# A change to a kernel

A Trainium2 kernel in raw Bass. Each change is traced through the code before it is run; then its result is given, and at the end why.

## The inputs

From the reference program:

~~~python
D_MODEL = 1024
BATCH = 1
SEQ = 1024
DEPTH = 1
GRID_W = 64
CTX_LEN = 256
N_BRANCH = 4
CONF_D = 512
CONF_K = 31
SSD_D = 768
SSD_HEADS = 12
SSD_HEAD_DIM = 64
SSD_GROUPS = 4
SSD_HPG = SSD_HEADS // SSD_GROUPS
SSD_STATE = 128
SSD_CONV_K = 3
SSD_CHUNK = 128
SSD_BC = SSD_GROUPS * SSD_STATE
SSD_XBC = SSD_D + 2 * SSD_BC
SSD_PROJ = SSD_D + SSD_XBC + 2 * SSD_HEADS
HY_D = 512
HY_ORDER = 2
HY_SHORT_K = 3
HY_EMB = 33
HY_BANDS = (HY_EMB - 1) // 2
HY_HID = 64
HY_N_FILT = HY_ORDER * 2 * HY_D
HY_MIN_DECAY = math.log(1e-2) / 1.5
HY_MAX_DECAY = math.log(1e-2) / 0.3
SC_D = 512
SC_K = 3
OFF_A = 0
OFF_B = OFF_A + 2 * CONF_D
OFF_C = OFF_B + SSD_PROJ
OFF_D = OFF_C + 3 * HY_D
OFF_G = OFF_D + 3 * SC_D
PROJ_TOTAL = OFF_G + N_BRANCH * D_MODEL
MOE_GROUPS = 4
MOE_EPG = 8
MOE_EXPERTS = MOE_GROUPS * MOE_EPG
MOE_TOP_K = 2
MOE_FF = 512
MOE_BLOCK = 128
DN_ALPHA = (2 * DEPTH) ** 0.25
DN_BETA = (8 * DEPTH) ** -0.25
LN_EPS = 1e-5
F32 = jnp.float32
~~~

The reference program's inputs, by name, type and shape:

~~~text
x: float32 [1, 1024, 1024]
c: float32 [1, 1024]
ctx: float32 [1, 256, 1024]
c_ctx: float32 [1024]
w_mod: float32 [1, 1024, 6144]
b_mod: float32 [1, 6144]
ln_g: float32 [1, 2, 1024]
ln_b: float32 [1, 2, 1024]
w_in: float32 [1, 1024, 10776]
conf_dw_w: float32 [1, 31, 512]
conf_dw_b: float32 [1, 512]
conf_ln_g: float32 [1, 512]
conf_ln_b: float32 [1, 512]
ssd_conv_w: float32 [1, 3, 1792]
ssd_conv_b: float32 [1, 1792]
ssd_a_log: float32 [1, 2, 12]
ssd_dt_bias: float32 [1, 2, 12]
ssd_d: float32 [1, 12]
ssd_norm_g: float32 [1, 768]
hy_short_w: float32 [1, 3, 1536]
hy_short_b: float32 [1, 1536]
hy_w1: float32 [1, 33, 64]
hy_b1: float32 [1, 64]
hy_w2: float32 [1, 64, 64]
hy_b2: float32 [1, 64]
hy_freq: float32 [1, 2, 64]
hy_w3: float32 [1, 64, 2048]
hy_bias: float32 [1, 2, 512]
sc_conv_w: float32 [1, 3, 512]
w_branch_a: float32 [1, 512, 1024]
w_branch_b: float32 [1, 768, 1024]
w_branch_c: float32 [1, 512, 1024]
w_branch_d: float32 [1, 512, 1024]
w_out: float32 [1, 1024, 1024]
rt_group_w: float32 [1, 1024, 4]
rt_group_b: float32 [1, 4]
rt_expert_w: float32 [1, 1024, 32]
rt_expert_b: float32 [1, 32]
ex_w_gate: float32 [1, 32, 1024, 512]
ex_w_up: float32 [1, 32, 1024, 512]
ex_w_down: float32 [1, 32, 512, 1024]
~~~

## The kernel

This version passes the check below. Parts that the changes do not touch are left out, as marked.

~~~python
import math
from dataclasses import dataclass
from contextlib import ExitStack, contextmanager
import numpy as np
import concourse.bass as bass
from concourse import mybir
F32 = mybir.dt.float32
F32R = mybir.dt.float32r
I32 = mybir.dt.int32
ALU = mybir.AluOpType
ACT = mybir.ActivationFunctionType
AX = mybir.AxisListType
P = 128
D = 1024
T = 1024
KT = D // P
TT = T // P
CTX = 256
GRID_W = 64
CONF_D = 512
CONF_K = 31
SSD_D = 768
HEADS = 12
# ... lines 24 to 26 left out
CHUNKS = T // P
# ... lines 28 to 31 left out
HY_HID = 64
SC_D = 512
MOE_GROUPS = 4
MOE_EPG = 8
EXPERTS = MOE_GROUPS * MOE_EPG
FF = 512
ALPHA = 2.0 ** 0.25
EPS = 1e-5
EXTRA = (2 * T - 1) // P + 1
SLOTS = EXPERTS + EXTRA
RING = 4
HALVES = ((0, 512), (512, 1024))
RADIX = 4
ORDER = np.concatenate([np.arange(r, T, RADIX) for r in range(RADIX)])
PER_R = TT // RADIX
KTILES = T // RADIX // P
CH_HALVES = 2
# ... lines 49 to 64 left out
    for step in CONV_STEPS:
# ... lines 66 to 72 left out
BIG = 1e30
# ... lines 74 to 104 left out
ROW_AT, N_ROWS = places(ROWS)
# ... lines 106 to 146 left out
    for step in CONV_STEPS:
# ... lines 148 to 154 left out
    kt, n = w.shape[0] // P, w.shape[1] // P
# ... lines 156 to 162 left out
        self.eng, self.sem, self.start, self.steps = eng, sem, 0, 0
    def step(self, ins):
        ins.then_inc(self.sem, 1)
        self.steps += 1
        return ins
    def wait(self):
        self.eng.wait_ge(self.sem, self.start + self.steps)
    @contextmanager
    def turns(self, i, turns, per):
        before, steps = self.start, self.steps
        self.start, self.steps = before + steps + i * per, 0
        yield
        assert self.steps == per, (self.steps, per)
        self.start, self.steps = before + steps + turns * per, 0
# ... lines 177 to 197 left out
        base, self.items = self.items, self.items + n
# ... lines 199 to 206 left out
        base, count, source, regular = self.segments[n]
# ... lines 208 to 238 left out
        sb = self.resident(ctx)
# ... lines 240 to 245 left out
        self.ones = sb("ones", [P, P])
# ... lines 247 to 249 left out
        self.ps = ctx.enter_context(nc.psum_tensor("ps", [P, 8, 512], F32))
# ... lines 251 to 255 left out
    def const(self, name, i=0, n=None):
        at, end = CONST_AT[name]
        return self.consts[:, at + i:end if n is None else at + i + n]
# ... lines 259 to 265 left out
            def sb(n, shape, dt=F32):
                return ctx.enter_context(nc.sbuf_tensor(f"{name}_{n}", shape, dt))
            def sem(n):
                s = nc.alloc_semaphore(f"{name}_{n}")
                sems.append(s)
                return s
# ... lines 272 to 274 left out
    def split_product(self, slot, upper, x_rest, x_upper, out, cols, kt=KT, ready=None):
        lo, hi = cols
# ... lines 277 to 290 left out
    def product(self, slot, rhs, out, cols, kt=KT):
# ... lines 292 to 297 left out
        sb = k.resident(ctx)
# ... lines 299 to 303 left out
    nc, a, ring, ps = k.nc, k.a, k.ring, k.ps
# ... lines 305 to 324 left out
        base = ring.claim(EARLY)
# ... lines 326 to 392 left out
                def modulated(pair):
                    act.wait_ge(ring.freed, ring.done(base + 2 * pair + 1))
                    nc.scalar.copy(mod_rows[:, 2 * pair * P:2 * (pair + 1) * P],
                                   ps[0:2, 6 + pair % 2, 0:2 * P]).then_inc(mod_read, 1)
# ... lines 397 to 475 left out
    nc, a, ring, ps = k.nc, k.a, k.ring, k.ps
# ... lines 477 to 481 left out
        bias_in, x_in, modulated, u_cast, u_split = (sem(x) for x in ("bias_in", "x_in", "modulated", "u_cast", "u_split"))
# ... lines 483 to 487 left out
        base = ring.claim(len(units))
# ... lines 489 to 607 left out
    for name, (lo, hi) in COL_AT.items():
# ... lines 609 to 612 left out
    rows = np.concatenate([ssd_dt_bias[0].ravel(), ssd_a_log[0].ravel(), ssd_d[0], hy_bias[0].ravel(),
                           rt_group_b[0], rt_expert_b[0], ln_g[0, 0], ln_b[0, 0], ln_g[0, 1], ln_b[0, 1],
                           b_mod[0, 2 * D:]])[None, :]
# ... lines 616 to 662 left out
    nc, a, ring, ps = k.nc, k.a, k.ring, k.ps
    n = 3 * HY_D // P
    base = ring.claim(n)
# ... lines 666 to 758 left out
        sb = k.resident(ctx)
# ... lines 760 to 765 left out
    nc, a, ring, ps = k.nc, k.a, k.ring, k.ps
# ... lines 767 to 770 left out
    base = ring.claim(full)
    width, ctx_at = T + CTX + 2, T + 2
# ... lines 773 to 788 left out
        step, log_decay, log_step, to_end, cum = (sb(x, [P, n, 2, HEADS]) for x in (
            "step", "log_decay", "log_step", "to_end", "cum"))
# ... lines 791 to 815 left out
        def wide(row):
            return row[:, :].unsqueeze(1).broadcast_to([P, n, H2])
# ... lines 818 to 1068 left out
def stage_scan(k, dt, merged):
    nc, a, ps = k.nc, k.a, k.ps
    half, PAIR = SSD_D // 2, 2 * P
    FIRST, DEEP = 11, 4
    with k.stage("scan") as (sb, sem):
# ... lines 1074 to 1076 left out
        rows = sb("rows", [P, 2, HEADS * P], F32R)
        eye, ones = sb("eye", [P, P], F32R), sb("ones", [P, P], F32R)
# ... lines 1079 to 1099 left out
        SEG = (0, 1, 7)
        def chunk(n):
            return CHUNKS - 1 - n
        def at(name, c, d, lo=0, hi=HEADS):
            return dt[name][:, c, d, lo:hi]
        def per_head(v, width=HD):
# ... lines 1106 to 1118 left out
        with nc.Block() as block:
# ... lines 1120 to 1275 left out
            def _(v):
# ... lines 1277 to 1301 left out
                def mix(n, q):
                    mine = grow_f[:, n % 2, 6 * q:6 * q + 6, :]
# ... lines 1304 to 1352 left out
def merge_part(k, name, sem, upper, y_upper, gates, prod, yT, yT_rest, kt, merged, norm=None, late=None, kept=0):
    nc, ring, ps, a = k.nc, k.ring, k.ps, k.a
    first, gated_tiles = prod is None, KT - kept
    base = ring.claim(KT + gated_tiles)
# ... lines 1357 to 1360 left out
    if norm is not None:
        y_tok, z_tok, y_out, z, gated, ss = norm
        z_in, gate_done, squared, mean_ready, root, normed, turned, out_ready = (sem(f"{name}_{x}") for x in (
# ... lines 1364 to 1383 left out
    def pool_program(pool):
# ... lines 1385 to 1392 left out
        if late is not None:
            pool.wait_ge(late_zero, 1)
            lo, hi = ROW_AT["b_late"]
# ... lines 1396 to 1449 left out
    def scalar_program(act, taken):
        def evacuate(c):
            act.wait_ge(turned, c + 1)
            for m in range(y_chan):
                ins = nc.scalar.activation(y_out[:, m, c * P:(c + 1) * P],
# ... lines 1455 to 1475 left out
        ch = chain[0]
        for part in range(2):
# ... lines 1478 to 1489 left out
    def vector_program(v, y_done, ahead):
        ch = chain[0]
# ... lines 1492 to 1506 left out
        def merge(i):
# ... lines 1508 to 1512 left out
            mine = merged[:, i, :]
# ... lines 1514 to 1625 left out
def stage_long_conv(k, q_tok, q_rest, y_cT, work, work_rest):
    nc, a, ring, ps = k.nc, k.a, k.ring, k.ps
    base = ring.claim(CONV_ITEMS)
# ... lines 1629 to 1633 left out
    with k.stage("lc") as (sb, sem):
# ... lines 1635 to 1656 left out
        with nc.Block() as block:
# ... lines 1658 to 1661 left out
            def _(pool):
                def keep(n):
                    lo, hi = HALVES[n % 2]
# ... lines 1665 to 1676 left out
            def _(pe):
# ... lines 1678 to 1697 left out
                def back(o, h, kt):
                    part = o * CH_HALVES + h
# ... lines 1700 to 1714 left out
                def gate_half(g, h):
# ... lines 1716 to 1722 left out
                    lo, hi = HALVES[h]
# ... lines 1724 to 1781 left out
            def _(v):
# ... lines 1783 to 1837 left out
                def gate(o, h):
                    for r in range(RADIX):
                        tiles = slice(r * PER_R, (r + 1) * PER_R)
# ... lines 1841 to 1858 left out
def conformer_part(k, sem, upper, y_aT, y_dT, room):
    nc, ring, ps = k.nc, k.ring, k.ps
    tiles = CONF_D // P
    rows = T // GRID_W
    centre = CONF_K // 2
    conf_items, items = 2 * tiles, 5 * tiles
    base = ring.claim(conf_items)
# ... lines 1866 to 1871 left out
    var_ready, root, scaled, silu_done = sem("var_ready"), sem("root"), sem("scaled"), sem("silu_done")
# ... lines 1873 to 1951 left out
    def vector_program(v, ahead):
        ch = Chain(v, dve)
        tt = nc.vector.tensor_tensor
# ... lines 1955 to 1958 left out
        def taps(t, first, end):
            acc = y_aT[:, t, :]
            for n in range(first, end):
# ... lines 1962 to 1969 left out
                lo, hi = max(0, -s) * GRID_W, (rows - max(0, s)) * GRID_W
                ch.wait()
                ins = nc.vector.scalar_tensor_tensor(
# ... lines 1973 to 2040 left out
        ch.wait()
        for t in range(tiles):
            tt(y_aT[:, t, :], y_aT[:, t, :], total, ALU.subtract).then_inc(centred, 1)
# ... lines 2044 to 2054 left out
        nc.vector.tensor_scalar(rstd, banks(6), 1.0 / CONF_D, EPS, ALU.mult, ALU.add).then_inc(var_ready, 1)
        v.wait_ge(root, 1)
        ch.step(nc.vector.reciprocal(rstd, rstd))
        ch.wait()
        v.wait_ge(squared, tiles)
# ... lines 2060 to 2064 left out
    def free_program(pe, q):
        sem, count = ((cg_ready, tiles), (xv_read, tiles), (bg_read, tiles), (var_ready, 1))[q]
        pe.wait_ge(sem, count)
    def done_program(v):
        v.wait_ge(silu_done, tiles)
    def taken_program(act):
        act.wait_ge(bg_read, tiles)
    return Part(lambda pool: None, tensor_program, scalar_program, vector_program, first_program, free_program,
                done_program, taken_program)
class LayerNorm:
    def __init__(self, k, sb, sem, g_row, b_row):
        self.k, self.g, self.b = k, g_row, b_row
        self.stats, self.mv = sb("ln_stats", [P, 2, 6]), sb("ln_mv", [P, 2])
        self.var, self.root = sem("ln_var"), sem("ln_root")
    def scalar(self, act, n):
        act.wait_ge(self.var, n + 1)
        self.k.nc.scalar.activation(self.mv[:, 1:2], self.mv[:, 1:2], ACT.Sqrt).then_inc(self.root, 1)
    def vector(self, v, ch, s, n, out, last_sem):
        nc = self.k.nc
        stt = nc.vector.scalar_tensor_tensor
        for h, (lo, hi) in enumerate(HALVES):
            ch.step(nc.vector.bn_stats(self.stats[:, h, :], s[:, lo:hi]))
        ch.wait()
        ch.step(nc.vector.bn_aggr(self.mv[:, :], self.stats[:, :, :]))
        ch.wait()
        nc.vector.tensor_scalar(self.mv[:, 1:2], self.mv[:, 1:2], EPS, None, ALU.add).then_inc(self.var, 1)
        ch.step(stt(out=s, in0=s, scalar=self.mv[:, 0:1], in1=self.g, op0=ALU.subtract, op1=ALU.mult))
        v.wait_ge(self.root, n + 1)
# ... lines 2093 to 2098 stand in the diff
    at, views = 0, {}
    for name, shape in shapes.items():
        n = math.prod(shape)
        v = flat[:, at:at + n]
        axes = "abc"[:len(shape)]
        if len(shape) > 1:
            v = v.rearrange(f"p ({' '.join(axes)}) -> p {' '.join(axes)}", **dict(zip(axes[1:], shape[1:])))
        views[name] = v
        at += n
    assert at <= flat.shape[1], (at, flat.shape)
    return views
def tail_stages(k, merged, merged_rest, rows):
    with ExitStack() as ctx:
        sb = k.resident(ctx)
# ... lines 2113 to 2117 left out
def stage_experts(k, rows, weights, plan, merged, merged_rest, early_in):
    nc, a, ps = k.nc, k.a, k.ps
    u = k.uT
    E, G = EXPERTS, MOE_GROUPS
# ... lines 2122 to 2127 stand in the diff
        w_out = u_raw[:, :, :].rearrange("p b (k n) -> p (b k) n", n=D)
        w_lo = u_rest[:, :, :].rearrange("p b (k n) -> p (b k) n", n=D)
        w_up = k.uT_upper
        w_rt, rt_b = sb("w_rt", [P, KT, 36]), sb("rt_b", [P, 36])
        ln_rows = sb("ln_rows", [P, 2, D])
        ln_at = nc.sbuf_base - 4 * 2 * D
        ln_g, ln_b = ln_rows[:, 0, :], ln_rows[:, 1, :]
        xh = sb("xh", [P, 4, D])
        xh_at = nc.sbuf_base - 4 * 4 * D
        x_res, h1 = xh[:, 0:2, :], xh[:, 2:4, :]
        su = sb("su", [P, 2, D])
        su_at = nc.sbuf_base - 4 * 2 * D
        s, u_chan = su[:, 0, :], su[:, 1, :].rearrange("p (k n) -> p k n", n=P)
        logits = sb("logits", [P, TT, 36])
        ln = LayerNorm(k, sb, sem, ln_g, ln_b)
# ... lines 2143 to 2148 stand in the diff
        hid = placed(nc, "ex_hid", [P, FF], F32, ln_at + 12 * FF)
        ids_f, gather_f = sb("ids_f", [P, SLOTS]), sb("gather_f", [P, SLOTS])
# ... lines 2151 to 2171 stand in the diff
        upper = [k.ring.rest[:, 2 * n:2 * n + 2, :].rearrange("p r n -> p (r n)") for n in range(2)]
        upper += [more[:, n, :] for n in range(2)]
# ... lines 2174 to 2181 left out
        mix_read, x_used, h_ready, h_out = sem("mix_read"), sem("x_used"), sem("h_ready"), [sem("h_out0"), sem("h_out1")]
        u_ready, u_turned, u_chan_ready, logit_mm, logit_ready = (sem(n) for n in (
            "u_ready", "u_turned", "u_chan_ready", "logit_mm", "logit_ready"))
        u_out = sem("u_out")
# ... lines 2186 to 2191 stand in the diff
        x_mm, x_cast, x_ready = sem("x_mm"), sem("x_cast"), sem("x_ready")
        g_ready, hid_ready = sem("g_ready"), sem("hid_ready")
# ... lines 2194 to 2215 left out
        with nc.Block() as block:
            @block.sync
            def _(sp):
# ... lines 2219 to 2222 left out
                for dst, src in small:
                    sp.dma_start(dst, src).then_inc(small_in, 16)
# ... lines 2225 to 2229 left out
                for b in range(2):
                    for m, name in enumerate(("ex_g", "ex_u", "ex_d")):
                        sp.dma_start(raw[m][:, b, :], item(a[name], b)).then_inc(w_in[m][b], 16)
                def load_block(i, b, e):
# ... lines 2234 to 2240 stand in the diff
                with sp.Fori(1, EXPERTS // 2) as j:
                    for b in range(2):
                        load_block(j * 2 + b, b, j * 2 + b)
                def extra(i, b, j):
                    e = sp.value_load(plan[0:1, bass.ds(i - EXPERTS, 1)], min_val=0, max_val=EXPERTS - 1)
                    load_block(i, b, e)
                extra_blocks(sp, extra)
# ... lines 2248 to 2257 stand in the diff
                pool.wait_ge(ids_ready, 2)
                def gather(i):
# ... lines 2260 to 2284 left out
            def _(pe):
# ... lines 2286 to 2291 left out
                def project(t):
# ... lines 2293 to 2295 left out
                    for kt in range(KT):
# ... lines 2297 to 2299 left out
                        for h, (lo, hi) in enumerate(HALVES):
                            bank = ps[:, 2 * (t % 2) + h, :]
                            nc.tensor.matmul(bank, up, w_up[:, kt, lo:hi], start=(kt == 0), stop=False)
                            nc.tensor.matmul(bank, lo_part, w_up[:, kt, lo:hi], start=False, stop=False)
                            mm = nc.tensor.matmul(bank, up, w_lo[:, kt, lo:hi], start=False, stop=(kt == KT - 1))
                    mm.then_inc(mix_mm, 1)
# ... lines 2306 to 2322 stand in the diff
                    if t == 1:
                        pe.wait_ge(rows_ready, 4)
                        pe.wait_ge(small_in, 64)
                    if t < TT:
                        project(t)
                    if t >= 2:
# ... lines 2329 to 2342 stand in the diff
                pe.sem_inc(x_mm, 1)
# ... lines 2344 to 2397 left out
            def _(act):
                def mod_row(part):
                    act.wait_ge(rows_mm, part + 1)
                    nc.scalar.activation(rows[:, part, :], ps[:, 2 * part:2 * part + 2, :].rearrange("p b n -> p (b n)"),
                                         ACT.Identity, bias=1.0 if part == 2 else 0.0).then_inc(rows_ready, 1)
                def cast_w_out(kt):
                    act.wait_ge(w_out_in[kt], 16)
                    nc.scalar.copy(w_up[:, kt, :], w_out[:, kt, :]).then_inc(w_cast, 1)
                def cast_merged(t):
                    if t >= RING:
                        act.wait_ge(mix_mm, t - RING + 1)
                    nc.scalar.copy(m_up[:, t % RING, :, :], merged[:, :, t * P:(t + 1) * P]).then_inc(m_cast, 1)
# ... lines 2410 to 2421 left out
                for t in range(TT):
# ... lines 2423 to 2433 stand in the diff
                    nc.scalar.copy(slot(m, b), chunk(raw, m, b)).then_inc(cast, 1)
                def cast_first(m):
                    act.wait_ge(w_in[m // 2][0], 16)
                    nc.scalar.copy(slot(m, 0), chunk(raw, m, 0)).then_inc(cast, 1)
# ... lines 2438 to 2444 stand in the diff
                for b in range(2):
# ... lines 2446 to 2448 left out
                def y_take(i):
# ... lines 2450 to 2452 left out
                    nc.scalar.copy(y, ps[:, 5:7, :].rearrange("p b n -> p (b n)")).then_inc(y_ready, 1)
                def body(i, b, j):
                    act.wait_ge(x_mm, i + 2)
                    nc.scalar.copy(x_up, ps[:, 2:4, :].rearrange("p b (k n) -> p (b k) n", n=P)).then_inc(x_cast, 1)
# ... lines 2457 to 2475 left out
            def _(v):
                ch = Chain(v, dve)
                def rest_w_out(kt):
                    v.wait_ge(w_cast, kt + 1)
                    nc.vector.tensor_tensor(w_lo[:, kt, :], w_out[:, kt, :], w_up[:, kt, :].bitcast(F32),
                                            ALU.subtract).then_inc(w_split, 1)
                def rest_merged(t):
                    v.wait_ge(m_cast, t + 1)
                    cols = slice(t * P, (t + 1) * P)
                    nc.vector.tensor_tensor(merged_rest[:, :, cols], merged[:, :, cols], m_up[:, t % RING, :, :].bitcast(F32),
                                            ALU.subtract).then_inc(m_split, 1)
# ... lines 2487 to 2489 left out
                for t in range(1, RING):
# ... lines 2491 to 2508 stand in the diff
                    v.wait_ge(x_res_in[b], 16 * (t // 2 + 1))
                    nc.vector.scalar_tensor_tensor(out=s, in0=x_res[:, b, :], scalar=ALPHA, in1=s,
                                                   op0=ALU.mult, op1=ALU.add).then_inc(x_used, 1)
# ... lines 2512 to 2593 stand in the diff
                do(ts(place_i[:, 0, :], place_i[:, 0, :], P - 1, None, ALU.bitwise_and))
                do(nc.vector.tensor_copy(at_f, place_i[:, :, :]))
                def hot_at(rows_of, width):
                    return rows_of.unsqueeze(2).broadcast_to([P, 2 * TT, width])
                def index(width):
                    return iota[:, 0:width].unsqueeze(1).broadcast_to([P, 2 * TT, width])
# ... lines 2600 to 2606 stand in the diff
                do(ts(gather_f[:, :], ps[:, 7, 0:SLOTS], float(T), -float(T), ALU.is_gt, ALU.mult))
                do(tt(gather_f[:, :], gather_f[:, :], ids_f[:, :], ALU.add))
                nc.vector.tensor_copy(gather_at[:, :], gather_f[:, :]).then_inc(ids_ready, 1)
                nc.vector.tensor_copy(scatter_at[:, :], ids_f[:, :]).then_inc(ids_ready, 1)
                do(tt(owner[0:1, :, :], ends[0:1, :].unsqueeze(1).broadcast_to([1, EXTRA, E]),
                      iota[0:1, 0:EXTRA].unsqueeze(2).broadcast_to([1, EXTRA, E]), ALU.is_le))
                do(reduce(owner_e[0:1, :], owner[0:1, :, :], AX.X, ALU.add))
# ... lines 2614 to 2619 stand in the diff
                do(tt(weights[:, 0, :], top, g_prob, ALU.mult))
                do(tt(weights[:, 1, :], weights[:, 0, :], which, ALU.mult))
# ... lines 2622 to 2628 left out
                def body(i, b, j):
                    v.wait_ge(x_cast, i + 1)
                    nc.vector.tensor_tensor(x_lo, ps[:, 2:4, :].rearrange("p b (k n) -> p (b k) n", n=P),
                                            x_up.bitcast(F32), ALU.subtract).then_inc(x_ready, 1)
# ... lines 2633 to 2637 left out
                    for h, bank in enumerate((0, 4)):
                        v.wait_ge(hid_cast, i * 2 + (h + 1))
                        part = slice(2 * h, 2 * h + 2)
                        nc.vector.tensor_tensor(hid_lo[:, part, :], ps[:, bank, 0:QF].rearrange("p (f n) -> p f n", n=P),
                                                hid_up[:, part, :].bitcast(F32), ALU.subtract).then_inc(hidc_ready, 1)
                fixed_blocks(v, body)
                extra_blocks(v, body)
def stage_combine(k, rows, weights, merged, early_in):
    nc, a, ps = k.nc, k.a, k.ps
    with k.stage("cb") as (sb, sem):
        y, h1 = (sb("y0", [P, TT, D]), k.spare), merged[:, :, :]
        ln_g, ln_b = k.uT[:, 5, :], k.uT[:, 6, :]
# ... lines 2650 to 2655 left out
        diag_set, mixed, mix_read, summed, act_own, spread_in, var_ready, root, inverse, scaled, ready = (sem(n) for n in (
# ... lines 2657 to 2660 left out
        with nc.Block() as block:
            @block.sync
            def _(sp):
                for t in range(TT):
                    for r in range(2):
                        sp.dma_start(y[r][:, t, :], a["y_rows"][r * T + t * P:r * T + (t + 1) * P, :]).then_inc(y_in[t], 16)
                    sp.dma_start(h1[:, t, :], a["h1"][t]).then_inc(h_in[t], 16)
# ... lines 2668 to 2685 left out
            def _(act):
# ... lines 2687 to 2690 left out
                for t in range(TT):
# ... lines 2692 to 2699 left out
                    nc.scalar.activation(rstd[:, t:t + 1], spread[:, t:t + 1], ACT.Sqrt).then_inc(root, 1)
            @block.vector
            def _(v):
                stt = nc.vector.scalar_tensor_tensor
# ... lines 2704 to 2746 left out
    for step, at in STEP_AT.items():
# ... lines 2748 to 2764 left out
def build_program(nc, a):
# ... lines 2766 to 2768 left out
    with ExitStack() as ctx:
# ... lines 2770 to 2774 left out
        with ExitStack() as branches:
# ... lines 2776 to 2779 left out
            rows = stage_mixers(k, y_cT, y_cT_rest, merged)
# ... lines 2781 to 2794 left out
~~~

## The check

Each version is built for the chip and then run in the instruction-level simulator with its race detector on. The run must end, and the outputs must be finite and agree with the reference within bounds. A version can fail by a data race, a semaphore race, a deadlock, NaN or inf, wrong values, a read of memory that it has not written, or a refusal by the build. The simulator fills memory that was never written with NaN and refuses most reads of bytes that still belong to an earlier tile.

## Change 1, to the kernel above

~~~diff
--- before.py
+++ after.py
@@ -2093,6 +2093,23 @@
         ch.step(nc.vector.reciprocal(self.mv[:, 1:2], self.mv[:, 1:2]))
         ch.wait()
         stt(out=out, in0=s, scalar=self.mv[:, 1:2], in1=self.b, op0=ALU.mult, op1=ALU.add).then_inc(last_sem, 1)
+    def modulated(self, v, ch, s, n, u, u_g, u_b, u_sem, out, last_sem):
+        nc = self.k.nc
+        stt = nc.vector.scalar_tensor_tensor
+        for h, (lo, hi) in enumerate(HALVES):
+            ch.step(nc.vector.bn_stats(self.stats[:, h, :], s[:, lo:hi]))
+        ch.wait()
+        ch.step(nc.vector.bn_aggr(self.mv[:, :], self.stats[:, :, :]))
+        ch.wait()
+        nc.vector.tensor_scalar(self.mv[:, 1:2], self.mv[:, 1:2], EPS, None, ALU.add).then_inc(self.var, 1)
+        ch.step(stt(out=u, in0=s, scalar=self.mv[:, 0:1], in1=u_g, op0=ALU.subtract, op1=ALU.mult))
+        v.wait_ge(self.root, n + 1)
+        ch.step(nc.vector.reciprocal(self.mv[:, 1:2], self.mv[:, 1:2]))
+        ch.wait()
+        stt(out=u, in0=u, scalar=self.mv[:, 1:2], in1=u_b, op0=ALU.mult, op1=ALU.add).then_inc(u_sem, 1)
+        ch.step(stt(out=s, in0=s, scalar=self.mv[:, 0:1], in1=self.g, op0=ALU.subtract, op1=ALU.mult))
+        ch.wait()
+        stt(out=out, in0=s, scalar=self.mv[:, 1:2], in1=self.b, op0=ALU.mult, op1=ALU.add).then_inc(last_sem, 1)
 def placed(nc, name, shape, dtype, offset):
     return nc.alloc_sbuf_tensor_at(name, shape, dtype, offset=offset)
 def carve(flat, shapes):
@@ -2122,6 +2139,7 @@
     HALF = KT * FF // 2
     QF = FF // 2
     CH, SLOT_N, AHEAD = 6, 4, 16
+    BATCH_N, QUARTERS = 4, 4
     with k.stage("ex") as (sb, sem):
         u_raw = sb("u_raw", [P, 2, KT * FF])
         u_rest = twin(nc, "ex_u_raw", [P, 2, KT * FF])
@@ -2143,6 +2161,7 @@
         more = placed(nc, "ex_upper", [P, 2, HALF], F32R, xh_at)
         in_block = placed(nc, "ex_in_block", [P, 2 * TT, P], F32R, su_at)
         of_block = sb("of_block", [P, 2 * TT, SLOTS], F32R)
+        of_block_at = nc.sbuf_base - 4 * 2 * TT * SLOTS
         hid_up = placed(nc, "ex_hid_up", [P, FF // P, P], F32R, ln_at)
         hid_lo = placed(nc, "ex_hid_lo", [P, FF // P, P], F32R, ln_at + 4 * FF)
         act_g = placed(nc, "ex_act_g", [P, FF], F32, ln_at + 8 * FF)
@@ -2151,21 +2170,27 @@
         none = sb("none", [P, SLOTS])
         gather_at, scatter_at = sb("gather_at", [P, SLOTS], I32), sb("scatter_at", [P, SLOTS], I32)
         place_i = sb("place_i", [P, 2, 2 * TT], I32)
+        picks = sb("picks", [P, 1000])
+        chosen_at = placed(nc, "ex_chosen_at", [P, 3 * TT * E], F32, of_block_at)
+        rt = carve(picks[:, :], {
+            "own": [BATCH_N, E], "miss": [BATCH_N, E], "cand": [BATCH_N, E], "before": [TT, E], "top": [TT],
+            "miss_g": [BATCH_N, G], "cand_g": [BATCH_N, G], "group": [BATCH_N], "best": [2, TT], "steps": [TT - 1],
+        })
+        own, miss, cand, before, top = (rt[n] for n in ("own", "miss", "cand", "before", "top"))
+        miss_g, cand_g, group, best, steps = (rt[n] for n in ("miss_g", "cand_g", "group", "best", "steps"))
+        rt = carve(chosen_at[:, :], {"hot": [2, TT, E], "chosen": [TT, E]})
+        hot, chosen = rt["hot"], rt["chosen"]
         rt = carve(rows[:, 0:3, :].rearrange("p r d -> p (r d)"), {
-            "own": [TT, E], "miss": [TT, E], "cand": [TT, E], "hot": [2, TT, E], "chosen": [TT, E],
-            "before": [TT, E], "place": [TT, E], "top": [TT], "miss_g": [TT, G], "cand_g": [TT, G],
-            "group": [TT], "g_exp": [TT, G], "g_prob": [TT], "best": [2, TT], "which": [TT], "every": [E],
-            "count": [E], "extra": [E], "scan": [2, E], "shift": [E], "dest": [2, TT], "at_f": [2, 2 * TT],
-            "owner": [EXTRA, E], "owner_e": [EXTRA],
+            "cand_w": [TT, E], "place": [TT, E], "g_exp": [TT, G], "g_prob": [TT], "which": [TT], "every": [E],
+            "count": [E], "over": [E, TT - 1], "extra": [2, E + E // 2], "shift": [E], "dest": [2, TT],
+            "at_f": [2, 2 * TT], "owner": [EXTRA, E], "owner_e": [EXTRA],
         })
-        own, miss, cand, hot, chosen, before, place = (rt[n] for n in (
-            "own", "miss", "cand", "hot", "chosen", "before", "place"))
-        top, miss_g, cand_g, group, g_exp, g_prob = (rt[n] for n in (
-            "top", "miss_g", "cand_g", "group", "g_exp", "g_prob"))
-        best, which, every, count, extra, scan, shift = (rt[n] for n in (
-            "best", "which", "every", "count", "extra", "scan", "shift"))
+        cand_w, place, g_exp, g_prob = (rt[n] for n in ("cand_w", "place", "g_exp", "g_prob"))
+        which, every, count, over, extra, shift = (rt[n] for n in (
+            "which", "every", "count", "over", "extra", "shift"))
         dest, at_f, owner, owner_e = rt["dest"], rt["at_f"], rt["owner"], rt["owner_e"]
         iota = k.const("iota")
+        u_g, u_b = rows[:, 2, :], rows[:, 1, :]
         flat = "p (b r) t -> p b (r t)"
         raw = (k.spare[:, :, :].rearrange(flat, b=2), u_raw, merged[:, :, :].rearrange(flat, b=2))
         rest = (k.uT_upper[:, :, :].rearrange(flat, b=2), u_rest, merged_rest[:, :, :].rearrange(flat, b=2))
@@ -2186,6 +2211,7 @@
         g_exp_in, g_exp_ready, d_ready, d_exp_ready, rank_in, rank_mm = (sem(n) for n in (
             "g_exp_in", "g_exp_ready", "d_ready", "d_exp_ready", "rank_in", "rank_mm"))
         hot_ready, ids_mm, ids_ready, plan_ready = (sem(n) for n in ("hot_ready", "ids_mm", "ids_ready", "plan_ready"))
+        before_ready, count_mm = sem("before_ready"), sem("count_mm")
         w_in = [[sem(f"{n}_in{b}") for b in range(2)] for n in "gud"]
         x_in = [sem("x_in0"), sem("x_in1")]
         cast, whole, used = sem("cast"), sem("whole"), sem("used")
@@ -2234,7 +2260,7 @@
                     for m, name in enumerate(("ex_g", "ex_u", "ex_d")):
                         sp.wait_ge(used, i * CH + (AHEAD - 2 * CH + 2 * m + 2))
                         sp.dma_start(raw[m][:, b, :], item(a[name], e)).then_inc(w_in[m][b], 16)
-                sp.wait_ge(u_turned, TT)
+                sp.wait_ge(u_turned, 2 * TT)
                 sp.wait_ge(u_out, 16 * TT)
                 sp.dma_start(k.uT[:, 5, :], k.row("ln_g2")).then_inc(early_in, 16)
                 sp.dma_start(k.uT[:, 6, :], k.row("ln_b2")).then_inc(early_in, 16)
@@ -2248,10 +2274,10 @@
             @block.gpsimd
             def _(pool):
                 for t in range(TT):
+                    pool.wait_ge(u_ready, t + 1)
+                    pool.dma_start(a["u_tok"][t * P:(t + 1) * P, :], u[:, t, :]).then_inc(u_out, 16)
                     pool.wait_ge(h_ready, t + 1)
                     pool.dma_start(a["h1"][t], h1[:, t % 2, :]).then_inc(h_out[t % 2], 16)
-                    pool.wait_ge(u_ready, t + 1)
-                    pool.dma_start(a["u_tok"][t * P:(t + 1) * P, :], u[:, t, :]).then_inc(u_out, 16)
                 for b in range(2):
                     pool.wait_ge(h_out[b], 16 * TT // 2)
                 pool.wait_ge(u_out, 16 * TT)
@@ -2306,17 +2332,19 @@
                 def turn(t):
                     pe.wait_ge(u_ready, t + 1)
                     if t:
-                        pe.wait_ge(u_chan_ready, t)
+                        pe.wait_ge(u_chan_ready, 2 * t)
                     for kt in range(KT):
                         mm = nc.tensor.transpose(ps[:, 4 + kt // 4, (kt % 4) * P:(kt % 4 + 1) * P],
                                                  u[:, t, kt * P:(kt + 1) * P], k.const("ident"))
-                    mm.then_inc(u_turned, 1)
+                        if kt % 4 == 3:
+                            mm.then_inc(u_turned, 1)
                 def route(t):
-                    pe.wait_ge(u_chan_ready, t + 1)
-                    if t:
-                        pe.wait_ge(logit_ready, t)
+                    if t >= 2:
+                        pe.wait_ge(logit_ready, t - 1)
                     for kt in range(KT):
-                        mm = nc.tensor.matmul(ps[:, 6, 0:36], u_chan[:, kt, :], w_rt[:, kt, :],
+                        if kt % 4 == 0:
+                            pe.wait_ge(u_chan_ready, 2 * t + kt // 4 + 1)
+                        mm = nc.tensor.matmul(ps[:, 6 + t % 2, 0:36], u_chan[:, kt, :], w_rt[:, kt, :],
                                               start=(kt == 0), stop=(kt == KT - 1))
                     mm.then_inc(logit_mm, 1)
                 for t in range(TT + 2):
@@ -2329,14 +2357,20 @@
                         route(t - 2)
                     if 1 <= t <= TT:
                         turn(t - 1)
+                def ranks(lo, hi):
+                    where = ps[:, 0, lo * E:hi * E]
+                    nc.tensor.matmul(where, k.ones[:, :], before[:, lo:hi, :].rearrange("p t e -> p (t e)"),
+                                     start=True, stop=False)
+                    return nc.tensor.matmul(where, k.const("before"), chosen[:, lo:hi, :].rearrange("p t e -> p (t e)"),
+                                            start=False, stop=True)
+                pe.wait_ge(before_ready, TT)
+                ranks(0, TT - 1)
                 pe.wait_ge(rank_in, 1)
-                rows_of = "p t e -> p (t e)"
-                nc.tensor.matmul(ps[:, 0, 0:TT * E], k.ones[:, :], before.rearrange(rows_of), start=True, stop=False)
-                nc.tensor.matmul(ps[:, 0, 0:TT * E], k.const("before"), chosen.rearrange(rows_of),
-                                 start=False, stop=True)
-                nc.tensor.matmul(ps[:, 1, 0:E], k.ones[:, :], every, start=True, stop=True).then_inc(rank_mm, 1)
-                pe.wait_ge(hot_ready, 2)
+                nc.tensor.matmul(ps[:, 1, 0:E], k.ones[:, :], every, start=True, stop=True).then_inc(count_mm, 1)
+                ranks(TT - 1, TT).then_inc(rank_mm, 1)
                 for n in range(2 * TT):
+                    if n % QUARTERS == 0:
+                        pe.wait_ge(hot_ready, 1 + n // QUARTERS + 1)
                     mm = nc.tensor.matmul(ps[:, 7, 0:SLOTS], in_block[:, n, :], of_block[:, n, :],
                                           start=(n == 0), stop=(n == 2 * TT - 1))
                 mm.then_inc(ids_mm, 1)
@@ -2423,11 +2457,12 @@
                     if t + RING - 1 < TT and t:
                         cast_merged(t + RING - 1)
                     ln.scalar(act, t)
-                    act.wait_ge(u_turned, t + 1)
-                    if t:
-                        act.wait_ge(logit_mm, t)
-                    nc.scalar.copy(u_chan, ps[:, 4:6, :].rearrange("p b (k n) -> p (b k) n", n=P)
-                                   ).then_inc(u_chan_ready, 1)
+                    for h in range(2):
+                        act.wait_ge(u_turned, 2 * t + h + 1)
+                        if t and h == 0:
+                            act.wait_ge(logit_mm, t)
+                        nc.scalar.copy(u_chan[:, 4 * h:4 * h + 4, :], ps[:, 4 + h, :].rearrange("p (k n) -> p k n", n=P)
+                                       ).then_inc(u_chan_ready, 1)
                 def cast_chunk(i, b, j, m):
                     act.wait_ge(w_in[m // 2][b], j * 16 + 16)
                     act.wait_ge(used, i * CH + (m + AHEAD - SLOT_N + 1))
@@ -2438,7 +2473,7 @@
                 cast_first(0)
                 cast_first(1)
                 act.wait_ge(g_exp_in, 1)
-                nc.scalar.activation(g_exp, cand_g, ACT.Exp).then_inc(g_exp_ready, 1)
+                nc.scalar.activation(g_exp, g_exp, ACT.Exp).then_inc(g_exp_ready, 1)
                 act.wait_ge(d_ready, 1)
                 nc.scalar.activation(which, which, ACT.Exp).then_inc(d_exp_ready, 1)
                 nc.scalar.preload_act_table(ACT.Silu)
@@ -2491,18 +2526,65 @@
                     rest_merged(t)
                 v.wait_ge(small_in, 64)
                 v.wait_ge(rows_ready, 4)
+                tt, ts, stt = nc.vector.tensor_tensor, nc.vector.tensor_scalar, nc.vector.scalar_tensor_tensor
+                reduce = nc.vector.tensor_reduce
+                def do(ins):
+                    ch.step(ins)
+                    ch.wait()
+                ch.step(tt(s, ln_b, rows[:, 2, :], ALU.mult))
+                ch.step(tt(u_g, ln_g, rows[:, 2, :], ALU.mult))
+                ch.step(ts(steps, iota[:, 1:TT], float(P), None, ALU.mult))
+                ch.wait()
+                do(tt(u_b, s, u_b, ALU.add))
                 def rest_chunk(i, b, m):
                     v.wait_ge(cast, i * CH + (m + 1))
                     nc.vector.tensor_tensor(chunk(rest, m, b), chunk(raw, m, b), slot(m, b).bitcast(F32),
                                             ALU.subtract).then_inc(whole, 1)
                 def take_logits(t):
                     v.wait_ge(logit_mm, t + 1)
-                    nc.vector.tensor_tensor(logits[:, t, :], ps[:, 6, 0:36], rt_b[:, :], ALU.add).then_inc(logit_ready, 1)
+                    nc.vector.tensor_tensor(logits[:, t, :], ps[:, 6 + t % 2, 0:36], rt_b[:, :],
+                                            ALU.add).then_inc(logit_ready, 1)
+                def pick(lo, hi):
+                    n = hi - lo
+                    def to_tiles(row, width):
+                        return row.unsqueeze(1).broadcast_to([P, n, width])
+                    def wide(w, width):
+                        return w.unsqueeze(2).broadcast_to([P, n, width])
+                    tiles, part = slice(lo, hi), slice(0, n)
+                    g = logits[:, tiles, 0:G]
+                    v.wait_ge(logit_ready, hi)
+                    do(reduce(top[:, tiles], g, AX.X, ALU.max))
+                    do(tt(miss_g[:, part, :], g, wide(top[:, tiles], G), ALU.is_lt))
+                    do(stt(out=cand_g[:, part, :], in0=miss_g[:, part, :], scalar=100.0,
+                           in1=to_tiles(iota[:, 0:G], G), op0=ALU.mult, op1=ALU.add))
+                    do(reduce(group[:, part], cand_g[:, part, :], AX.X, ALU.min))
+                    do(tt(miss_g[:, part, :], to_tiles(iota[:, 0:G], G), wide(group[:, part], G), ALU.not_equal))
+                    do(ts(miss_g[:, part, :], miss_g[:, part, :], -BIG, None, ALU.mult))
+                    for q in range(n):
+                        ch.step(tt(own[:, q, :].rearrange("p (g e) -> p g e", g=G),
+                                   logits[:, lo + q, G:G + E].rearrange("p (g e) -> p g e", g=G),
+                                   miss_g[:, q, :].unsqueeze(2).broadcast_to([P, G, MOE_EPG]), ALU.add))
+                    ch.wait()
+                    for r in range(2):
+                        do(reduce(best[:, r, tiles], own[:, part, :], AX.X, ALU.max))
+                        do(tt(miss[:, part, :], own[:, part, :], wide(best[:, r, tiles], E), ALU.is_lt))
+                        do(stt(out=cand[:, part, :], in0=miss[:, part, :], scalar=100.0,
+                               in1=to_tiles(iota[:, 0:E], E), op0=ALU.mult, op1=ALU.add))
+                        do(reduce(group[:, part], cand[:, part, :], AX.X, ALU.min))
+                        do(tt(hot[:, r, tiles, :], to_tiles(iota[:, 0:E], E), wide(group[:, part], E), ALU.is_equal))
+                        if r == 0:
+                            do(stt(out=own[:, part, :], in0=hot[:, 0, tiles, :], scalar=-3 * BIG, in1=own[:, part, :],
+                                   op0=ALU.mult, op1=ALU.add))
+                    do(tt(chosen[:, tiles, :], hot[:, 0, tiles, :], hot[:, 1, tiles, :], ALU.add))
+                def sum_before(lo, hi):
+                    for t in range(lo, hi):
+                        v.wait_ge(before_ready, t)
+                        tt(before[:, t, :], before[:, t - 1, :], chosen[:, t - 1, :], ALU.add).then_inc(before_ready, 1)
                 for t in range(TT):
                     b = t % 2
                     v.wait_ge(mix_mm, t + 1)
                     if t:
-                        v.wait_ge(u_ready, t)
+                        v.wait_ge(h_ready, t)
                     nc.vector.tensor_tensor(s, ps[:, 2 * b:2 * b + 2, :].rearrange("p b n -> p (b n)"),
                                             rows[:, 0, :], ALU.mult).then_inc(mix_read, 1)
                     v.wait_ge(mix_read, t + 1)
@@ -2512,82 +2594,54 @@
                     v.wait_ge(x_used, t + 1)
                     if t >= 2:
                         v.wait_ge(h_out[b], 16 * (t // 2))
-                    ln.vector(v, ch, s, t, h1[:, b, :], h_ready)
-                    v.wait_ge(h_ready, t + 1)
-                    ch.step(nc.vector.tensor_tensor(s, h1[:, b, :], rows[:, 2, :], ALU.mult))
-                    ch.wait()
-                    nc.vector.tensor_tensor(u[:, t, :], s, rows[:, 1, :], ALU.add).then_inc(u_ready, 1)
+                    ln.modulated(v, ch, s, t, u[:, t, :], u_g, u_b, u_ready, h1[:, b, :], h_ready)
                     if 1 <= t and t + RING - 1 < TT:
                         rest_merged(t + RING - 1)
                     if t >= 2:
                         take_logits(t - 2)
+                    if t == BATCH_N + 1:
+                        pick(0, BATCH_N)
+                        nc.vector.memset(before[:, 0, :], 0.0).then_inc(before_ready, 1)
+                        sum_before(1, BATCH_N + 1)
                 take_logits(TT - 2)
+                pick(BATCH_N, TT - 1)
+                sum_before(BATCH_N + 1, TT)
                 take_logits(TT - 1)
-                v.wait_ge(logit_ready, TT)
-                def do(ins):
-                    ch.step(ins)
-                    ch.wait()
+                pick(TT - 1, TT)
+                v.wait_ge(h_ready, TT)
+                v.wait_ge(before_ready, TT)
+                tt(every, before[:, TT - 1, :], chosen[:, TT - 1, :], ALU.add).then_inc(rank_in, 1)
                 def to_tiles(row, width):
                     return row.unsqueeze(1).broadcast_to([P, TT, width])
                 def wide(w, width):
                     return w.unsqueeze(2).broadcast_to([P, TT, width])
-                tt, ts, stt = nc.vector.tensor_tensor, nc.vector.tensor_scalar, nc.vector.scalar_tensor_tensor
-                reduce = nc.vector.tensor_reduce
-                g = logits[:, :, 0:G]
-                do(reduce(top, g, AX.X, ALU.max))
-                do(tt(miss_g, g, wide(top, G), ALU.is_lt))
-                tt(cand_g, g, wide(top, G), ALU.subtract).then_inc(g_exp_in, 1)
-                v.wait_ge(g_exp_ready, 1)
-                do(reduce(g_prob, g_exp, AX.X, ALU.add))
-                do(nc.vector.reciprocal(g_prob, g_prob))
-                do(stt(out=cand_g, in0=miss_g, scalar=100.0, in1=to_tiles(iota[:, 0:G], G),
-                       op0=ALU.mult, op1=ALU.add))
-                do(reduce(group, cand_g, AX.X, ALU.min))
-                do(tt(miss_g, to_tiles(iota[:, 0:G], G), wide(group, G), ALU.not_equal))
-                do(ts(miss_g, miss_g, -BIG, None, ALU.mult))
-                for t in range(TT):
-                    ch.step(tt(own[:, t, :].rearrange("p (g e) -> p g e", g=G),
-                               logits[:, t, G:G + E].rearrange("p (g e) -> p g e", g=G),
-                               miss_g[:, t, :].unsqueeze(2).broadcast_to([P, G, MOE_EPG]), ALU.add))
+                tt(which, best[:, 1, :], best[:, 0, :], ALU.subtract).then_inc(d_ready, 1)
+                tt(g_exp, logits[:, :, 0:G], wide(top, G), ALU.subtract).then_inc(g_exp_in, 1)
+                for n in range(2):
+                    ch.step(nc.vector.memset(extra[:, n, 0:E // 2], 0.0))
+                v.wait_ge(count_mm, 1)
+                do(nc.vector.tensor_copy(count, ps[:, 1, 0:E]))
+                do(tt(over, count.unsqueeze(2).broadcast_to([P, E, TT - 1]),
+                      steps.unsqueeze(1).broadcast_to([P, E, TT - 1]), ALU.is_gt))
+                base = E // 2
+                do(reduce(extra[:, 1, base:], over, AX.X, ALU.add))
+                ch.step(ts(shift, extra[:, 1, base:], -1.0, float(E - 1), ALU.mult, ALU.add))
                 ch.wait()
-                for r in range(2):
-                    do(reduce(best[:, r, :], own, AX.X, ALU.max))
-                    do(tt(miss, own, wide(best[:, r, :], E), ALU.is_lt))
-                    do(stt(out=cand, in0=miss, scalar=100.0, in1=to_tiles(iota[:, 0:E], E),
-                           op0=ALU.mult, op1=ALU.add))
-                    do(reduce(group, cand, AX.X, ALU.min))
-                    do(tt(hot[:, r, :, :], to_tiles(iota[:, 0:E], E), wide(group, E), ALU.is_equal))
-                    if r == 0:
-                        do(stt(out=own, in0=hot[:, 0, :, :], scalar=-3 * BIG, in1=own,
-                               op0=ALU.mult, op1=ALU.add))
-                do(tt(chosen, hot[:, 0, :, :], hot[:, 1, :, :], ALU.add))
-                do(nc.vector.memset(before[:, 0, :], 0.0))
-                for t in range(1, TT):
-                    do(tt(before[:, t, :], before[:, t - 1, :], chosen[:, t - 1, :], ALU.add))
-                tt(every, before[:, TT - 1, :], chosen[:, TT - 1, :], ALU.add).then_inc(rank_in, 1)
-                tt(which, best[:, 1, :], best[:, 0, :], ALU.subtract).then_inc(d_ready, 1)
+                ch.step(tt(shift, shift, iota[:, 0:E], ALU.subtract))
+                for n, step in enumerate((1, 2, 4, 8, 16)):
+                    old = extra[:, 1 - n % 2, :]
+                    do(tt(extra[:, n % 2, base:], old[:, base:], old[:, base - step:base - step + E], ALU.add))
+                ends = extra[:, 0, base:]
+                do(tt(shift, shift, ends, ALU.add))
                 v.wait_ge(rank_mm, 1)
-                do(nc.vector.tensor_copy(count, ps[:, 1, 0:E]))
-                do(ts(extra, count, float(P), None, ALU.is_gt))
-                for n in range(2, TT):
-                    do(stt(out=extra, in0=count, scalar=float(n * P), in1=extra, op0=ALU.is_gt, op1=ALU.add))
-                for n, step in enumerate((1, 2, 4, 8, 16)):
-                    dst = scan[:, n % 2, :]
-                    old = extra if n == 0 else scan[:, 1 - n % 2, :]
-                    ch.step(nc.vector.tensor_copy(dst[:, 0:step], old[:, 0:step]))
-                    do(tt(dst[:, step:E], old[:, step:E], old[:, 0:E - step], ALU.add))
-                ends = scan[:, 0, :]
-                do(tt(shift, ends, extra, ALU.subtract))
-                do(ts(shift, shift, float(E - 1), None, ALU.add))
-                do(tt(shift, shift, iota[:, 0:E], ALU.subtract))
                 rank = ps[:, 0, 0:TT * E].rearrange("p (t e) -> p t e", e=E)
-                do(ts(cand, rank, float(P), float(P), ALU.is_ge, ALU.mult))
-                do(tt(cand, cand, to_tiles(shift, E), ALU.mult))
-                do(tt(place, cand, rank, ALU.add))
+                do(ts(cand_w, rank, float(P), float(P), ALU.is_ge, ALU.mult))
+                do(tt(cand_w, cand_w, to_tiles(shift, E), ALU.mult))
+                do(tt(place, cand_w, rank, ALU.add))
                 do(stt(out=place, in0=to_tiles(iota[:, 0:E], E), scalar=float(P), in1=place, op0=ALU.mult, op1=ALU.add))
                 for r in range(2):
-                    do(tt(cand, hot[:, r, :, :], place, ALU.mult))
-                    do(reduce(dest[:, r, :], cand, AX.X, ALU.add))
+                    do(tt(cand_w, hot[:, r, :, :], place, ALU.mult))
+                    do(reduce(dest[:, r, :], cand_w, AX.X, ALU.add))
                 do(nc.vector.tensor_copy(place_i[:, 0, :], dest.rearrange("p r t -> p (r t)")))
                 ch.step(ts(place_i[:, 1, :], place_i[:, 0, :], 7, None, ALU.logical_shift_right))
                 ch.wait()
@@ -2600,7 +2654,11 @@
                 do(tt(of_block[:, :, :], index(SLOTS), hot_at(at_f[:, 1, :], SLOTS), ALU.is_equal))
                 tt(of_block[:, :, :], of_block[:, :, :].bitcast(F32), hot_at(k.const("assign"), SLOTS),
                    ALU.mult).then_inc(hot_ready, 1)
-                tt(in_block[:, :, :], index(P), hot_at(at_f[:, 0, :], P), ALU.is_equal).then_inc(hot_ready, 1)
+                for q in range(QUARTERS):
+                    mine = slice(q * 2 * TT // QUARTERS, (q + 1) * 2 * TT // QUARTERS)
+                    size = [P, 2 * TT // QUARTERS, P]
+                    tt(in_block[:, mine, :], iota[:, 0:P].unsqueeze(1).broadcast_to(size),
+                       at_f[:, 0, mine].unsqueeze(2).broadcast_to(size), ALU.is_equal).then_inc(hot_ready, 1)
                 v.wait_ge(ids_mm, 1)
                 do(ts(none[:, :], ps[:, 7, 0:SLOTS], 0.0, float(8 * T), ALU.is_equal, ALU.mult))
                 do(stt(out=ids_f[:, :], in0=ps[:, 7, 0:SLOTS], scalar=1.0, in1=none[:, :], op0=ALU.subtract, op1=ALU.add))
@@ -2614,6 +2672,9 @@
                 do(ts(owner_e[0:1, :], owner_e[0:1, :], float(E - 1), None, ALU.min))
                 do(nc.vector.tensor_copy(plan[:, 0:EXTRA], owner_e[0:1, :]))
                 nc.vector.tensor_copy(plan[:, EXTRA:EXTRA + 1], ends[0:1, E - 1:E]).then_inc(plan_ready, 1)
+                v.wait_ge(g_exp_ready, 1)
+                do(reduce(g_prob, g_exp, AX.X, ALU.add))
+                do(nc.vector.reciprocal(g_prob, g_prob))
                 v.wait_ge(d_exp_ready, 1)
                 do(ts(top, which, 1.0, None, ALU.add))
                 do(nc.vector.reciprocal(top, top))
~~~

### Trace

1. Hunks in order.
 - `LayerNorm.modulated`: writes `u` and `out`; uses `mv`, `stats`, `var`, `root`.
 - `BATCH_N`, `QUARTERS`: constants.
 - `of_block_at`: base for an overlay.
 - `picks` [P,1000], `chosen_at`, and a new carve of `rows`; `u_g`, `u_b` alias rows 2 and 1.
 - `before_ready`, `count_mm`: new semaphores.
 - SP: `u_turned` target becomes 2*TT.
 - Pool: the `u` store moves before the `h1` store.
 - PE: half-tile turns, logit banks 6 and 7, split `ranks`, `hot_ready` by quarters.
 - ACT: half copies into `u_chan`; Exp in place on `g_exp`.
 - Vector: `u_g`, `u_b`, `steps`, batched `pick`, `sum_before`, new scan, quartered `in_block`, late `g_prob`.

2. Sizes. `picks` holds 3*128 + 256 + 8 + 16 + 16 + 4 + 16 + 7 = 707 of 1000 floats. `chosen_at` is 3*8*32 = 768 floats; SLOTS = 32 + 16 = 48, so `of_block` is 16*48 = 768, an exact fit. The `rows` carve is 256+256+32+8+8+32+32+224+96+32+16+32+512+16 = 1552 of 3072. `picks` adds 4000 bytes per partition; the total cannot be formed from the printed lines.

3. Does the algebra of `modulated` hold? `s = ln_b * rows2`, `u_g = ln_g * rows2`, `u_b = s + rows1`. Then u = (s-mean)*u_g*rstd + u_b, which equals h*rows2 + rows1. The same `mv` later gives h1, and `s` is untouched until `ch.step(stt(out=s, ...))`. The values agree.

4. Can the setup or `modulated` race with itself? `ch.step(tt(s, ln_b, rows[:, 2, :]...))` reads row 2, and the next instruction overwrites it. This is a write after a read on one engine. The Trainium skill (the VectorE page) says the next op does not start until the pipe empties, and warns only that a read after a write needs a semaphore. The read-after-write of `s` and `rows[:,1,:]` sits behind `ch.wait()`. In `modulated`, the first write of `u` is a step, and `ch.wait()` precedes its in-place reread and the read of the reciprocal. The final `stt` is behind another wait. The raw row is read nowhere else in the printed stage.

5. Next trip: `s` is rewritten after `v.wait_ge(h_ready, t)`. The last reader of `s` is exactly the `stt` that increments `h_ready`. The `u` instruction also reads `mv`, but it is earlier in the strict FIFO than that increment. `h1` of t=2 waits `h_out[0]` >= 16; Pool issues that store after `u_ready` 1 and `h_ready` 1. Both are reached, so the swap in Pool makes no cycle.

6. Turns. For t=0 PE increments `u_turned` to 1 after bank 4 and to 2 after bank 5. ACT waits 1, then 2. At t=1 PE waits `u_chan_ready` >= 2, both halves read. At t=7 it waits 14, and the total is 16, matching SP's 2*TT. ACT overwrites `u_chan` at h=0 only after `logit_mm` >= t; h=1 is later on ACT. PE writing bank 5 while ACT reads bank 4 concerns different banks.

7. Logits. `route(2)` waits `logit_ready` >= 1, so bank 6 from t=0 has been read. `route(7)` waits 6, so bank 7 from t=5 has been read. `route(0)` waits `u_chan_ready` 1 at kt=0 and 2 at kt=4; `route(7)` ends at 16. Banks 6 and 7 were read by `mod_row(3)`, and PE waits `rows_ready` 4 at t=1 before any route. Is there a cycle? Vector at t=5 takes logits 3, needing `route(3)` in PE trip 5, which precedes `turn(4)` and needs only `turn(3)` and `logit_ready` 2. PE trip 9 needs `logit_ready` 6, supplied by vector trip 7. All are reachable.

8. Picks. At t=5 `take_logits(3)` makes `logit_ready` 4, and `pick(0,4)` waits 4. `pick(4,7)` waits 7 after `take_logits(6)`; `pick(7,8)` waits 8. `own` rows are local, `q` in 0..3, 0..2, 0. Every dependent read follows `do` or `ch.wait`. `before_ready`: memset gives 1, `sum_before(1,5)` gives 5, `sum_before(5,8)` gives 8. At t=4 `chosen[3]` is read and lies inside the first batch; t=7 reads `chosen[6]`, from the second.

9. PE `ranks(0,7)` waits 8, so `before[0:7]` and `chosen[0:7]` are complete, while vector writes tile 7 of `chosen`, which is other bytes. `every` follows in `rank_in`, which also orders `chosen[7]`. Does `start=True` on columns 224..255 of bank 0 damage columns 0..223? The Trainium skill (the PSUM page) says `first_mm` clears bits, not data, and the first group has already ended; nothing accumulates there again. Banks 0 and 1 were last read by vector for t=6, before `before_ready` reached 8. Vector then reads bank 1 after `count_mm` while PE writes bank 0, so they do not collide, and bank 0 waits for `rank_mm`.

10. Reuse of `rows` begins with `every`, after `h_ready` 8. Row 1 and row 2 readers belong to earlier vector work, and `logit_mm` 8 implies `u_ready` 8. `of_block` overwrites `hot` and `chosen` after the vector's `do` reads and after `rank_mm`, behind both rank products on PE. `in_block` covers `su`: `s` closes by `h_ready`, `u_chan` by `logit_mm` 8.

11. Extra blocks. `steps` is 128..896, and counting `count > step` matches the old sum. Each `extra` row has 16 zeros, then 32 values. Step 1 reads columns 15..46; step 16 reads 0..31. The five passes write rows 0,1,0,1,0, so `ends` is row 0. `shift` = 31 - extra - iota + ends, the old formula. Both pads are covered by the next `do`, and the unwaited `shift` step is covered by the scan's waits.

12. Quarters: PE waits 2, 3, 4, 5 at n = 0, 4, 8, 12. Vector gives 1 for `of_block` and four more, for tiles 0:4 to 12:16. One in-order engine supplies all of them. Vector reads bank 7 only after `ids_mm`; the logits in bank 7 were read earlier.

13. Exponentials: vector signals `d_ready`, then `g_exp_in`; ACT waits for them in the other order, harmless since neither blocks vector. `g_exp` is written by vector, then exponentiated in place; `g_prob` reads it after `g_exp_ready`. `top` is overwritten after that too. The operands of these exponentials are fp32 in SBUF, and there is at most one PSUM tensor input per vector instruction.

14. Weighing: no wait exceeds its supply and no new read precedes its writer. The riskiest access is the overlay of `of_block` on `chosen`, closed by `v.wait_ge(rank_mm, 1)`. Residual risk lies in the same-engine overwrite of row 2 and in the 4000 added bytes. The forecast is that the version passes.

Verdict before the run: it passes the check (chance of passing: 80 in 100).

### Result

The version passed the check.

## Why change 1 passed

A near version failed with a data race:

~~~text
PsumBankConflict: PSUM bank conflict (core 0): DVE READ(ps) and the earlier PE WRITE(ps) both use PSUM bank 6, partitions 0-31, and nothing orders them: the earlier instruction is PE instruction #6801 and engine DVE is only synchronized with PE instructions through #6751.
Prior Instruction I-12946 :  PE Matmult out=[dt.float32@ps_set+3108:[[4096, 128], [1, 36]]] in=[dt.float32@ex_w_rt_set+36:[[288, 128], [1, 36]], dt.float32@ex_su_set+1152:[[2048, 128], [1, 128]]] start_tensor_calc=False stop_tensor_calc=False tile_size=(128, 128) tile_position=(0, 0) 
[cut]
~~~

From that version to this one:

~~~diff
--- before.py
+++ after.py
@@ -2340,8 +2340,10 @@
                             mm.then_inc(u_turned, 1)
                 def route(t):
+                    if t >= 2:
+                        pe.wait_ge(logit_ready, t - 1)
                     for kt in range(KT):
                         if kt % 4 == 0:
                             pe.wait_ge(u_chan_ready, 2 * t + kt // 4 + 1)
-                        mm = nc.tensor.matmul(ps[:, 6, 36 * t:36 * (t + 1)], u_chan[:, kt, :], w_rt[:, kt, :],
+                        mm = nc.tensor.matmul(ps[:, 6 + t % 2, 0:36], u_chan[:, kt, :], w_rt[:, kt, :],
                                               start=(kt == 0), stop=(kt == KT - 1))
                     mm.then_inc(logit_mm, 1)
@@ -2541,5 +2543,5 @@
                 def take_logits(t):
                     v.wait_ge(logit_mm, t + 1)
-                    nc.vector.tensor_tensor(logits[:, t, :], ps[:, 6, 36 * t:36 * (t + 1)], rt_b[:, :],
+                    nc.vector.tensor_tensor(logits[:, t, :], ps[:, 6 + t % 2, 0:36], rt_b[:, :],
                                             ALU.add).then_inc(logit_ready, 1)
                 def pick(lo, hi):
~~~

The place most likely to break is the logit product on PE beside the logit read on DVE. `take_logits(t)` waits only for `logit_mm` t+1, and PE may by then be inside `route(t + 1)`. Here the product goes to `ps[:, 6 + t % 2, 0:36]`, so that write falls in the other bank. `pe.wait_ge(logit_ready, t - 1)` holds tile t until tile t-2, which used the same bank, has been read.

The near version kept every tile in bank 6 at columns `36 * t:36 * (t + 1)` and had no `logit_ready` wait. Its message fits. PE's output offset 3108 is 6*512 + 36, tile 1's columns. The `w_rt` offset 36 and the `su` offset 1152 = 1024 + 128 both give kt = 1. The DVE instruction is cut off; it is likely `take_logits(0)`, reading columns 0 to 35.

The deciding rule is in the Trainium skill's PSUM page and in the message. Two engines must be ordered by bank and quadrant, so disjoint columns do not help. The kernel before the change used bank 6 alone, protected by `pe.wait_ge(logit_ready, t)`.

The trace in hindsight. Step 7 decided it: `route(2)` waits `logit_ready` 1 and `route(7)` waits 6, as recounted. It tested reuse of one bank and left unsaid that adjacent tiles use different banks, which is what the near version lacked.

Step 4 is false in "warns only that a read after a write needs a semaphore": the VectorE page also says "A next op that is not held starts earlier". The pass settles the checker's view of that overwrite of row 2, not the chip's.

The pass also settles step 2's open space total, which rested on left-out lines, and step 14's `of_block` overlay. The counts 707, 768 and 1552 recompute.

To carry over. When a change relaxes the wait between a PE product and its DVE read in PSUM, check that the products PE may now run ahead on fall in another bank, and that a wait covers the bank's reuse; separate columns of one bank are not enough.
